# A change to a kernel

A Trainium2 kernel in raw Bass. Each change is traced through the code before it is run; then its result is given, and at the end why.

## The inputs

From the reference program:

~~~python
D_MODEL = 1024
BATCH = 1
SEQ = 512
DEPTH = 1
D_MIX = D_MODEL
D_ATT = D_MIX // 2
D_HYENA = D_MIX - D_ATT
DIFF_HEAD_DIM = 64
V_HEAD_DIM = 2 * DIFF_HEAD_DIM
N_DIFF_HEADS = D_ATT // V_HEAD_DIM
N_HYENA_GROUPS = 8
HYENA_GROUP_DIM = D_HYENA // N_HYENA_GROUPS
D_IN = 3 * D_ATT + 3 * D_HYENA
HYENA_SHORT_CONV = 3
HYENA_EMB_DIM = 33
HYENA_FILTER_ORDER = 64
HYENA_DECAY_TARGET = 1e-2
HYENA_FAST_DECAY = 0.3
HYENA_SLOW_DECAY = 1.5
D_FF = 2816
REL_BUCKETS = 32
REL_MAX_DIST = 128
Q_BLOCK = 128
RMS_EPS = 1e-6
kernel_name = "hymba_diffattn_hyena_macaron_encoder"
F32 = jnp.float32
_drawn_inputs = setup_inputs
def setup_inputs(seed: int = 0) -> dict:
    key = jax.random.key(seed)
    ks = iter(jax.random.split(key, 48))
    def nrm(shape, scale):
        return jax.random.normal(next(ks), shape, F32) * scale
    def gain(shape):
        return 1.0 + nrm(shape, 0.02)
    D, L, FO, E = D_MODEL, DEPTH, HYENA_FILTER_ORDER, HYENA_EMB_DIM
    return {
        "x": nrm((BATCH, SEQ, D), 1.0),
        "rel_bias": nrm((REL_BUCKETS, N_DIFF_HEADS), 0.2),
        "ffn1_norm": gain((L, D)),
        "ffn1_w_gate": nrm((L, D, D_FF), D ** -0.5),
        "ffn1_w_up": nrm((L, D, D_FF), D ** -0.5),
        "ffn1_w_down": nrm((L, D_FF, D), D_FF ** -0.5),
        "mix_norm": gain((L, D)),
        "w_in": nrm((L, D, D_IN), D ** -0.5),
        "lambda_q1": nrm((L, DIFF_HEAD_DIM), 0.1),
        "lambda_k1": nrm((L, DIFF_HEAD_DIM), 0.1),
        "lambda_q2": nrm((L, DIFF_HEAD_DIM), 0.1),
        "lambda_k2": nrm((L, DIFF_HEAD_DIM), 0.1),
        "diff_subln": gain((L, V_HEAD_DIM)),
        "hy_conv_w": nrm((L, HYENA_SHORT_CONV, 3 * D_HYENA), HYENA_SHORT_CONV ** -0.5),
        "hy_conv_b": nrm((L, 3 * D_HYENA), 0.02),
        "hy_f_w1": nrm((L, E, FO), E ** -0.5),
        "hy_f_b1": nrm((L, FO), 0.02),
        "hy_f_w2": nrm((L, FO, FO), FO ** -0.5),
        "hy_f_b2": nrm((L, FO), 0.02),
        "hy_f_w3": nrm((L, FO, FO), FO ** -0.5),
        "hy_f_b3": nrm((L, FO), 0.02),
        "hy_f_w4": nrm((L, FO, 2 * D_HYENA), FO ** -0.5),
        "hy_f_freq": gain((L, FO)),
        "hy_bias": nrm((L, D_HYENA), 1.0),
        "hy_out_norm": gain((L, D_HYENA)),
        "w_out": nrm((L, D_MIX, D), D_MIX ** -0.5),
        "ffn2_norm": gain((L, D)),
        "ffn2_w_gate": nrm((L, D, D_FF), D ** -0.5),
        "ffn2_w_up": nrm((L, D, D_FF), D ** -0.5),
        "ffn2_w_down": nrm((L, D_FF, D), D_FF ** -0.5),
        "final_norm": gain((D,)),
    }
def setup_inputs(seed=0):
    import zlib
    import numpy as np
    out = dict(_drawn_inputs(seed))
    spreads = {}
    factors = {'ffn1_norm': 4.617,
     'lambda_k1': 8.0,
     'lambda_q2': 8.0,
     'diff_subln': 7.276,
     'hy_conv_b': 2.856,
     'hy_f_b1': 3.487,
     'hy_f_b2': 3.319,
     'hy_f_b3': 2.706,
     'hy_f_freq': 5.004,
     'hy_out_norm': 5.692,
     'ffn2_norm': 8.0,
     'final_norm': 2.777}
    for name, (base, spread) in spreads.items():
        noise = np.random.default_rng([zlib.crc32(name.encode()), seed]).standard_normal(out[name].shape)
        drawn = base * np.exp(spread * noise) if base else spread * noise
        out[name] = __import__('jax').numpy.asarray(drawn.astype(out[name].dtype))
    for name, factor in factors.items():
        out[name] = (out[name] * factor).astype(out[name].dtype)
    return out
~~~

## The kernel

This version passes the check below. Parts that the changes do not touch are left out, as marked.

~~~python
from contextlib import ExitStack
import math
import numpy as np
import concourse.bass as bass
from concourse import mybir
F32 = mybir.dt.float32
F32R = mybir.dt.float32r
ALU = mybir.AluOpType
ACT = mybir.ActivationFunctionType
AX = mybir.AxisListType
P = 128
D = 1024
S = 512
FF = 2816
KD = D // P
NF = FF // P
NT = S // P
HEADS = 4
DK = 64
NG = 4
# ... lines 21 to 33 left out
N_MIX = N_DOWN1 + 3 * KD
N_OUT = N_MIX + 6 * HEADS
N_FF2 = N_OUT + KD
# ... lines 37 to 47 stand in the diff
COLS = {}
_at = 0
for _name, _n in (("ffn1_norm", KD), ("mix_norm", KD), ("ffn2_norm", KD), ("final_norm", KD),
# ... lines 51 to 58 left out
def build(nc, a, out):
    ctx = ExitStack()
    with ctx:
        def sem(name):
            return ctx.enter_context(nc.semaphore(name))
# ... lines 64 to 66 left out
        def place(name, shape, dt=F32, at=None):
            size = 4 * int(np.prod(shape[1:]))
            if at is None:
                at = top[0]
                top[0] += (size + 31) // 32 * 32
            t = nc.alloc_sbuf_tensor_at(name, shape, dt, offset=at)
            return t, at
        resid, _ = place("resid", [P, KD, S])
        x_hi, x_hi_at = place("x_hi", [P, KD, S], F32R)
        x_lo, x_lo_at = place("x_lo", [P, KD, S], F32R)
        raw, _ = place("raw", [P, RAW, 8, P])
        w_hi, _ = place("w_hi", [P, SPLIT, 8, P], F32R)
        w_lo, _ = place("w_lo", [P, SPLIT, 8, P], F32R)
        ident, _ = place("ident", [P, P])
        ones, _ = place("ones", [P, P])
        halves, _ = place("halves", [P, P])
        cols, _ = place("cols", [P, NCOLS])
        eps, _ = place("eps", [P, 1])
        rinv, _ = place("rinv", [P, S])
        ssq, _ = place("ssq", [P, S])
        lam_in, _ = place("lam_in", [P, 4, DK])
        lam, _ = place("lam", [P, 8])
        mix_r, _ = place("mix_r", [P, 48])
        soft, _ = place("soft", [P, 8])
        mlp_c, _ = place("mlp_c", [FO, 4])
        cos_t, _ = place("cos_t", [P, NT, FQ])
        sin_t, _ = place("sin_t", [P, NT, FQ])
        cos_i, _ = place("cos_i", [P, 2, S])
        sin_i, _ = place("sin_i", [P, 2, S])
        act3, _ = place("act3", [FO, S])
        silu, silu_at = place("silu", [P, 2, S])
        mlp_u, tmp2_at = place("mlp_u", [FO, S])
        mlp_k, _ = place("mlp_k", [FO, S])
        _, vec_at = place("vec_room", [P, 2, S])
        hid_at = top[0]
        h_hi, _ = place("h_hi", [P, NF, S], F32R)
        h_lo, _ = place("h_lo", [P, NF, S], F32R)
# ... lines 104 to 107 left out
        hdiff, _ = place("hdiff", [P, NT, S])
# ... lines 109 to 111 left out
        k_t, _ = place("k_t", [P, S])
        v_t, _ = place("v_t", [P, S])
        v_nat, _ = place("v_nat", [P, NT, P])
        attn, attn_at = place("attn", [P, NT, S])
        attn_t, attn_t_at = place("attn_t", [P, NT, S])
        att_o, att_o_at = place("att_o", [P, HEADS, S])
        zpad, _ = place("zpad", [P, 3, 520])
        x0c, _ = place("x0c", [P, NG, S])
        vx, _ = place("vx", [P, NG, S])
        vx_nat, vx_nat_at = place("vx_nat", [P, NT, S])
        assert top[0] <= end
        sq, _ = place("sq", [P, 2, S], at=silu_at)
        logit, _ = place("logit", [P, 2, S], at=silu_at)
        prob, _ = place("prob", [P, 2, S], at=tmp2_at)
        conv, _ = place("conv", [P, 2, S], at=vec_at)
        vec, _ = place("vec", [HEADS, 2 * S], at=vec_at)
        decay, _ = place("decay", [P, NT, S], at=attn_at)
        decay_b, _ = place("decay_b", [P, S], at=attn_t_at)
        w4, _ = place("w4", [FO, 2 * D_HY], at=att_o_at)
        spec_p, _ = place("spec_p", [P, NT, S], at=attn_at)
        spec_q, _ = place("spec_q", [P, NT, S], at=attn_t_at)
        prod, _ = place("prod", [P, 8, S], at=hsum_at)
        sig, _ = place("sig", [P, 4, S], at=x_lo_at)
        even, _ = place("even", [P, 4, S], at=x_hi_at)
        row0, _ = place("row0", [1, 2, S], at=silu_at)
        hy_o, _ = place("hy_o", [P, NG, S], at=hsum_at + 4 * NT * S)
        kern_p, _ = place("kern_p", [P, NT, S], at=x_hi_at + 4 * 4 * S)
        kern_q, _ = place("kern_q", [P, NT, S], at=x_lo_at + 4 * 4 * S)
        x_nat, _ = place("x_nat", [P, NT, D], at=hid_at)
        late_at = hid_at + 4 * (2 * NF - 7) * S
        z_t, _ = place("z_t", [EMB, S], at=late_at)
        w1, _ = place("w1", [EMB, FO], at=late_at + 4 * S)
        w2, _ = place("w2", [FO, FO], at=late_at + 4 * (S + FO))
        act_a, _ = place("act_a", [FO, 2, S], at=late_at + 4 * 2 * S)
        w3, _ = place("w3", [FO, FO], at=late_at + 4 * 4 * S)
        rel, _ = place("rel", [BUCKETS, HEADS], at=late_at + 4 * (4 * S + FO))
        onehot, _ = place("onehot", [BUCKETS, 2 * S], at=late_at + 4 * 5 * S)
        ma_hi, _ = place("ma_hi", [P, HEADS, S], F32R, at=q_t_at)
        ma_lo, _ = place("ma_lo", [P, HEADS, S], F32R, at=tmp2_at)
        mh_hi, _ = place("mh_hi", [P, NG, S], F32R, at=attn_at)
        mh_lo, _ = place("mh_lo", [P, NG, S], F32R, at=attn_t_at)
        squares, _ = place("squares", [P, HEADS, S], at=x_hi_at)
        squares_h, _ = place("squares_h", [P, NG, S], at=x_lo_at)
        x_fin, _ = place("x_fin", [P, KD, S], at=x_lo_at)
        o_nat, _ = place("o_nat", [P, NT, D], at=x_hi_at)
        rcol, _ = place("rcol", [P, 8], at=silu_at)
        bank = [ctx.enter_context(nc.psum_tensor(f"bank{i}", [P, S], F32)) for i in range(8)]
        vec_dram = nc.dram_tensor("vec_dram", [HEADS, 2 * S], F32, kind="Internal").ap()
        raw_landed = [sem(f"raw_landed{i}") for i in range(RAW)]
        w_hi_made, w_split, w_used = sem("w_hi_made"), sem("w_split"), sem("w_used")
        x_landed = [sem(f"x_landed{k}") for k in range(4)]
        gain_landed = sem("gain_landed")
        ident_landed, cols_landed, mlp_landed, lam_landed, dft_landed, late_landed, filt_landed = (
            sem(n) for n in ("ident_landed", "cols_landed", "mlp_landed", "lam_landed",
                             "dft_landed", "late_landed", "filt_landed"))
        vec_stored, stored = sem("vec_stored"), sem("stored")
        bias_landed = [sem(f"bias_landed{i}") for i in range(2)]
        consts_set, halves_zero, pads_set = sem("consts_set"), sem("halves_zero"), sem("pads_set")
        x_turned, resid_set, resid_sq, ssq_added, x_hi_made, x_split = (
            sem(n) for n in ("x_turned", "resid_set", "resid_sq", "ssq_added", "x_hi_made", "x_split"))
        ssq_summed, root_made, rinv_made = sem("ssq_summed"), sem("root_made"), sem("rinv_made")
        gate_scaled, gate_act, up_scaled, h_made, h_hi_made, h_split = (
            sem(n) for n in ("gate_scaled", "gate_act", "up_scaled", "h_made", "h_hi_made", "h_split"))
        mlp_sum, mlp_arg, mlp_act, vec_sum, vec_set = (
            sem(n) for n in ("mlp_sum", "mlp_arg", "mlp_act", "vec_sum", "vec_set"))
        lam_dot, lam_exp = sem("lam_dot"), sem("lam_exp")
        filt_sum, filt_read, filt_set = sem("filt_sum"), sem("filt_read"), sem("filt_set")
        proj_read, score_sum, logit_set, max_set, prob_set, attn_set = (
            sem(n) for n in ("proj_read", "score_sum", "logit_set", "max_set", "prob_set", "attn_set"))
        v_turned, v_set, attn_turned, attn_t_set, pv_sum, att_o_set = (
# ... lines 182 to 187 stand in the diff
        mix_wide = sem("mix_wide")
        mix_sq, mix_col_sum, mix_root, mix_inv, mix_spread, mix_scaled, mix_hi_made, mix_split = (
            sem(n) for n in ("mix_sq", "mix_col_sum", "mix_root", "mix_inv", "mix_spread", "mix_scaled",
                             "mix_hi_made", "mix_split"))
        fin_set, fin_turned, fin_nat_even, col_sum, col_root, out_scaled = (
            sem(n) for n in ("fin_set", "fin_turned", "fin_nat_even", "col_sum", "col_root", "out_scaled"))
        fin_nat_odd = sem("fin_nat_odd")
        dve_chain = sem("dve_chain")
        def wait(eng, s, count):
            if not (isinstance(count, int) and count <= 0):
                eng.wait_ge(s, count)
# ... lines 199 to 205 left out
        N_STAGE = [0, N_DOWN1, N_OUT, N_DOWN2]
# ... lines 207 to 209 left out
        def _(sp):
            def load(src, kb, n0, stride=0, i=0):
                slot = n0 % RAW
                wait(sp, w_split, number(n0 - RAW + 1, stride, i))
# ... lines 214 to 216 left out
                sp.dma_start(dst, src).then_inc(raw_landed[slot], 16)
            def others():
                sp.dma_start(z_t[:], a["c_z"]).then_inc(mlp_landed, 16)
                sp.dma_start(w1[:], a["hy_f_w1"][0]).then_inc(mlp_landed, 16)
                with nc.allow_non_contiguous_dma(reason="columns of constants"):
# ... lines 222 to 225 left out
                    for name, key in (("mix_norm", "mix_norm"), ("ffn2_norm", "ffn2_norm"),
                                      ("conv_b", "hy_conv_b"), ("hy_bias", "hy_bias"), ("hy_out_norm", "hy_out_norm"),
                                      ("subln", "diff_subln")):
                        src = a[key].rearrange("o (k p) -> p (o k)", p=P)
                        sp.dma_start(cols[:, COLS[name]:COLS[name] + src.shape[1]], src).then_inc(cols_landed, 16)
# ... lines 231 to 276 left out
            for t in range(NT):
                wait(sp, out_scaled, t + 1)
# ... lines 279 to 281 left out
        def _(pool):
# ... lines 283 to 289 left out
            def squares(s):
                wait(pool, ssq_summed, s)
                nc.gpsimd.memset(ssq[:], 0.0).then_inc(ssq_added, 1)
                with pool.Fori(0, KD // 2) as i:
                    for b in range(2):
                        pool.wait_ge(resid_sq, number(KD * s + b + 1, 2, i))
                        pool.wait_ge(ssq_added, number((KD + 1) * s + b + 1, 2, i))
                        nc.gpsimd.tensor_tensor(ssq[:], ssq[:], sq[:, b, :], ALU.add).then_inc(ssq_added, 1)
# ... lines 298 to 303 left out
            nc.gpsimd.memset(zpad[:], 0.0).then_inc(pads_set, 1)
            for h in range(HEADS):
# ... lines 306 to 311 stand in the diff
        def _(act):
            act.dma_start(ident[:], a["c_ident"]).then_inc(ident_landed, 16)
# ... lines 314 to 316 left out
            def split(kb, n0, stride=0, i=0):
                slot, half = n0 % RAW, n0 % SPLIT
                act.wait_ge(raw_landed[slot], number(16 * (n0 // RAW + 1), 16 * stride // RAW, i))
                wait(act, w_used, number(n0 - SPLIT + 1, stride, i))
                nc.scalar.copy(w_hi[:, half, 0:kb, :], raw[:, slot, 0:kb, :]).then_inc(w_hi_made, 1)
            def resid_block(s, j, stride=0, i=0):
                at = number(j, stride, i)
                act.wait_ge(resid_set, number(KD * s + j + 1, stride, i))
                wait(act, ssq_added, number((KD + 1) * s + j, stride, i))
# ... lines 326 to 335 left out
            def gate_up(ffn, n_first, i, first=False):
                for b in range(2):
# ... lines 338 to 346 left out
                    wait(act, h_made, number(f0 - 1, 2, i))
# ... lines 348 to 375 left out
            def exps(h, qb):
                for c in range(2):
                    n = 2 * (NT * h + qb) + c
                    act.wait_ge(max_set, n + 1)
                    wait(act, attn_set, NT * h + qb)
                    nc.scalar.activation(prob[:, c, :], logit[:, c, :], ACT.Exp, bias=soft[:, c:c + 1],
                                         scale=-1.0, accum_out=soft[:, 2 + c:3 + c]).then_inc(prob_set, 1)
            def tap(h, m):
                act.wait_ge(proj_read, 6 * h + 3 + m + 1)
                if m:
                    wait(act, vx_set, h)
# ... lines 387 to 393 left out
            def attended(h):
                for kt in range(NT):
                    act.wait_ge(attn_turned, NT * h + kt + 1)
                    nc.scalar.copy(attn_t[:, kt, :], bank[4 + kt % 2][:]).then_inc(attn_t_set, 1)
                act.wait_ge(pv_sum, h + 1)
                nc.scalar.copy(att_o[:, h, :].rearrange("p (t q) -> p t q", t=NT), back_to_front(bank[6][:])).then_inc(att_o_set, 1)
            for h in range(HEADS):
# ... lines 401 to 409 left out
                split(8, n + 2)
                if h:
                    turned_values(h - 1)
                    attended(h - 1)
                split(8, n + 3)
                act.wait_ge(v_turned, h + 1)
                nc.scalar.copy(v_nat[:], bank[7][:].rearrange("p (t c) -> p t c", t=NT)).then_inc(v_set, 1)
                split(8, n + 4)
                exps(h, 0)
                split(8, n + 5)
                exps(h, 1)
                tap(h, 0)
                split(8, n + 6)
                exps(h, 2)
                tap(h, 1)
            def mix_square(k):
                act.wait_ge(att_o_set if k < 4 else hy_o_set, k % 4 + 1)
                src, dst = (att_o, squares) if k < 4 else (hy_o, squares_h)
                nc.scalar.activation(dst[:, k % 4, :], src[:, k % 4, :], ACT.Square).then_inc(mix_sq, 1)
# ... lines 429 to 435 stand in the diff
                act.wait_ge(mix_inv, 3)
                few = mix_r[:, 16 + 8 * g:24 + 8 * g]
                nc.scalar.copy(squares_h[:, g, :].rearrange("p (c w) -> p c w", w=64),
                               bass.AP(few.tensor, few.offset, [few.ap[0], [1, 8], [0, 64]])).then_inc(mix_wide, 1)
            def mix_hi(k):
                act.wait_ge(mix_scaled, k + 1)
                dst, gain = (ma_hi[:, k, :], col("subln")) if k < 4 else (mh_hi[:, k - 4, :], col("hy_out_norm", k - 4))
                src = att_o[:, k, :] if k < 4 else hy_o[:, k - 4, :]
                nc.scalar.activation(dst, src, ACT.Copy, scale=gain).then_inc(mix_hi_made, 1)
            exps(3, 3)
            tap(3, 2)
            def kernel_even(k):
                act.wait_ge(kern_sum, k + 1)
                nc.scalar.copy(sig[:, k, :], bank[2 * (k % 2)][:]).then_inc(kern_even, 1)
            def forward_even(f):
                for k in range(2):
                    act.wait_ge(dft_sum, 4 * f + 2 * k + 1)
                    nc.scalar.copy(even[:, 2 * f + k, :], bank[FORWARD_BANKS[f][2 * k]][:]).then_inc(spec_even, 1)
            split(8, N_OUT + 1)
            kernel_even(0)
            for k in range(3):
                mix_square(k)
# ... lines 458 to 484 stand in the diff
                        resid_block(2, 2 * pair)
                        resid_block(2, 2 * pair + 1)
# ... lines 487 to 498 left out
        def _(dve):
            links = [0]
            def link(ins):
                links[0] += 1
                ins.then_inc(dve_chain, 1)
                dve.wait_ge(dve_chain, links[0])
            def split(kb, n0, stride=0, i=0):
                slot, half = n0 % RAW, n0 % SPLIT
                dve.wait_ge(w_hi_made, number(n0 + 1, stride, i))
                nc.vector.tensor_tensor(w_lo[:, half, 0:kb, :], raw[:, slot, 0:kb, :],
                                        w_hi[:, half, 0:kb, :].bitcast(F32), ALU.subtract).then_inc(w_split, 1)
            def resid_add(s, j, stride=0, i=0):
                at = number(j, stride, i)
                per = PER_BLOCK[s]
                if s == 2:
                    dve.wait_ge(w_used, N_OUT + OUT_DONE[j // 2] + 1)
# ... lines 515 to 518 left out
                if s == 2:
                    ins = nc.vector.tensor_tensor(resid[:, at, :], resid[:, at, :], acc, ALU.add)
                else:
                    ins = nc.vector.scalar_tensor_tensor(resid[:, at, :], acc, 0.5, resid[:, at, :], ALU.mult, ALU.add)
                ins.then_inc(resid_set, 1)
            def resid_split(s, j, stride=0, i=0):
                at = number(j, stride, i)
                dve.wait_ge(x_hi_made, number(KD * s + j + 1, stride, i))
                nc.vector.scalar_tensor_tensor(x_lo[:, at, :], resid[:, at, :], cols[:, bass.ds(at + COLS[GAIN[s]], 1)],
                                               x_hi[:, at, :].bitcast(F32), ALU.mult, ALU.subtract).then_inc(x_split, 1)
# ... lines 529 to 619 left out
            def project(h, m, dst):
                n = 6 * h + m
                dve.wait_ge(w_used, N_MIX + n + 1)
                src, r = bank[n % 2][:], rinv[:]
                if m == 0:
                    src, r = (x.rearrange("p (t q) -> p t q", t=NT) for x in (src, r))
                    dst = back_to_front(dst)
                nc.vector.tensor_tensor(dst, src, r, ALU.mult).then_inc(proj_read, 1)
            def filters(t):
# ... lines 629 to 633 left out
                nc.vector.tensor_tensor(back, b, decay_b[:] if t == 0 else decay[:, t, :], ALU.mult).then_inc(filt_read, 1)
                dve.wait_ge(filt_read, 2 * t + 2)
                nc.vector.tensor_tensor(hsum[:, t, :], hdiff[:, t, :], back, ALU.add).then_inc(filt_set, 1)
                nc.vector.tensor_tensor(hdiff[:, t, :], hdiff[:, t, :], back, ALU.subtract).then_inc(filt_set, 1)
            def logits(h, qb):
                if qb == 0:
                    dve.wait_ge(bias_landed[h % 2], 16 * (h // 2 + 1))
                for c in range(2):
                    n = 2 * (NT * h + qb) + c
                    dve.wait_ge(score_sum, n + 1)
                    wait(dve, prob_set, n - 1)
                    near = bias[:, h % 2, (NT - 1 - qb) * P:(NT - 1 - qb) * P + S]
                    nc.vector.scalar_tensor_tensor(logit[:, c, :], bank[2 + c][:], -(DK ** -0.5), near,
                                                   ALU.mult, ALU.subtract).then_inc(logit_set, 1)
# ... lines 648 to 651 left out
            def combine(h, qb):
# ... lines 653 to 658 left out
                nc.vector.scalar_tensor_tensor(attn[:, qb, :], prob[:, 0, :], soft[:, 4:5], prob[:, 1, :],
                                               ALU.mult, ALU.add).then_inc(attn_set, 1)
# ... lines 661 to 665 left out
            def values(h):
                taps(h, 2)
                nc.vector.tensor_tensor(vx[:, h, :], conv[:, 0, :], conv[:, 1, :], ALU.mult).then_inc(vx_set, 1)
            dve.wait_ge(pads_set, 1)
            for h in range(HEADS):
# ... lines 671 to 681 left out
                split(8, n + 2)
                project(h, 0, q_t[:])
                split(8, n + 3)
# ... lines 685 to 688 left out
                project(h, 1, k_t[:])
                project(h, 2, v_t[:])
                logits(h, 0)
                split(8, n + 4)
                combine(h, 0)
                logits(h, 1)
                split(8, n + 5)
                project(h, 3, zpad[:, 0, 1:S + 1])
                combine(h, 1)
                taps(h, 0)
                logits(h, 2)
                split(8, n + 6)
# ... lines 701 to 708 stand in the diff
                at, n = ((0, 12), (12, 4), (16, 32))[part]
                dve.wait_ge(mix_root, part + 1)
                nc.vector.reciprocal(mix_r[:, at:at + n], mix_r[:, at:at + n]).then_inc(mix_inv, 1)
            def mix_scale(k):
                dve.wait_ge(mix_spread, k + 1)
                dst = att_o[:, k, :] if k < 4 else hy_o[:, k - 4, :]
                nc.vector.scalar_tensor_tensor(dst, dst, (1.0 - LAMBDA_INIT) if k < 4 else 1.0, bank[MIX_BANK[k]][:],
                                               ALU.mult, ALU.mult).then_inc(mix_scaled, 1)
            def mix_lo(k):
                dve.wait_ge(mix_hi_made, k + 1)
                src, hi, lo, gain = ((att_o[:, k, :], ma_hi[:, k, :], ma_lo[:, k, :], col("subln")) if k < 4 else
                                     (hy_o[:, k - 4, :], mh_hi[:, k - 4, :], mh_lo[:, k - 4, :], col("hy_out_norm", k - 4)))
# ... lines 721 to 726 stand in the diff
                                                    bank[LONG_BANKS[g]][:].rearrange("p (r m) -> p m r", r=2),
                                                    ALU.mult, ALU.add))
                nc.vector.tensor_tensor(hy_o[:, g, :], hy_o[:, g, :], x0c[:, g, :], ALU.mult).then_inc(hy_o_set, 1)
            def kernel_spectrum(k):
                dve.wait_ge(kern_even, k + 1)
                f = k % 2
                evens, odd = sig[:, k, :], bank[2 * f + 1]
                dst = kern_p if k < 2 else kern_q
                nc.vector.tensor_tensor(dst[:, f, :], evens, odd[:], ALU.add)
                x, y = (evens, odd[:]) if k < 2 else (odd[:], evens)
                ins = nc.vector.tensor_tensor(dst[:, 2 + f, :], x, y, ALU.subtract)
                if k == 2:
                    link(ins)
                    ins = nc.vector.tensor_copy(kern_q[0:1, 2, :], odd[0:1, :])
                ins.then_inc(kern_set, 1)
            kernel_spectrum(0)
            split(8, N_OUT + 1)
# ... lines 744 to 753 stand in the diff
            mix_invert(1)
            mix_scale(3)
            mix_lo(3)
            dve.wait_ge(kern_set, 5)
            def mult(dst, x, y):
                return nc.vector.tensor_tensor(dst, x, y, ALU.mult)
            for f in range(2):
                cos_even, sin_even = even[:, 2 * f, :], even[:, 2 * f + 1, :]
                cos_odd, sin_odd = (bank[FORWARD_BANKS[f][k]] for k in (1, 3))
                near_a, far_a, near_b, far_b = (sig[:, i, :] for i in range(4))
                near_p, far_p, near_q, far_q = kern_p[:, f, :], kern_p[:, 2 + f, :], kern_q[:, f, :], kern_q[:, 2 + f, :]
                dve.wait_ge(spec_even, 2 * f + 1)
                dve.wait_ge(dft_sum, 4 * f + 2)
                nc.vector.tensor_tensor(near_a, cos_even, cos_odd[:], ALU.add)
# ... lines 768 to 773 stand in the diff
                    link(ins)
                    nc.vector.tensor_copy(sig[0:1, 2, :], even[0:1, 1, :])
# ... lines 776 to 793 stand in the diff
                    link(ins)
                    nc.vector.tensor_copy(sig[0:1, 0, :], prod[0:1, 0, :])
                    ins = nc.vector.tensor_copy(sig[0:1, 1, :], prod[0:1, 2, :])
# ... lines 797 to 826 stand in the diff
                        for j in (2 * pair, 2 * pair + 1):
                            resid_add(2, j)
# ... lines 829 to 836 left out
            link(nc.vector.reciprocal(rcol[:, 4:8], rcol[:, 0:4]))
# ... lines 838 to 843 left out
            for t in range(NT):
                nc.vector.tensor_scalar(o_nat[:, t, :], o_nat[:, t, :], rcol[:, 4 + t:5 + t], None, ALU.mult).then_inc(out_scaled, 1)
        @block.tensor
        def _(pe):
            def tile(dst, operand, n0, stride=0, i=0, first=True, last=True, ready=None):
                half = n0 % SPLIT
                pe.wait_ge(w_split, number(n0 + 1, stride, i))
# ... lines 851 to 863 left out
            def gate_up(ffn, n_first, i, first=False, other=None):
                for b in range(2):
                    f0 = NF * ffn + b
                    n = n_first + 2 * b
                    wait(pe, h_split, number(f0 - 1, 2, i))
# ... lines 869 to 874 left out
            def down(s, i, first=False):
                for j in range(4):
                    pe.wait_ge(resid_set, number(KD * s + j - 1, 4, i))
# ... lines 878 to 881 left out
            def mlp(k):
                src = (z_t[:], act_a[:, 0, :], act_a[:, 1, :])[k]
                if k == 0:
                    pe.wait_ge(mlp_landed, 16 * 8)
                wait(pe, mlp_act, k)
                nc.tensor.matmul(bank[6][0:FO, :], (w1, w2, w3)[k][:], src, start=True, stop=True).then_inc(mlp_sum, 1)
            pe.wait_ge(ident_landed, 16)
            for j in range(KD):
                if j % 2 == 0:
                    pe.wait_ge(x_landed[j // 2], 16)
                wait(pe, resid_set, j - 3)
# ... lines 893 to 907 left out
            def project(h, m):
                n = 6 * h + m
                wait(pe, proj_read, n - 1)
                tile(bank[n % 2][:], x_ops, N_MIX + n, ready=(x_split, KD) if n == 0 else None)
            def scores(h, qb):
                for c in range(2):
                    wait(pe, logit_set, 2 * (NT * h + qb) + c - 1)
# ... lines 915 to 919 left out
            def turn_values(h):
                pe.wait_ge(vx_set, h + 1)
                pe.wait_ge(v_set, min(h + 1, HEADS))
# ... lines 923 to 925 left out
            def attend(h):
                pe.wait_ge(attn_set, NT * (h + 1))
                def turn(kt):
                    wait(pe, attn_t_set, NT * h + kt - 1)
# ... lines 930 to 935 left out
                wait(pe, att_o_set, h)
                for kt in range(NT):
                    pe.wait_ge(attn_t_set, NT * h + kt + 1)
# ... lines 939 to 942 left out
            for h in range(HEADS):
# ... lines 944 to 947 left out
                if h == 0:
                    pe.wait_ge(filt_landed, 16 * 3)
                    pe.wait_ge(root_made, 2)
                    for t in range(NT):
                        wait(pe, filt_read, 2 * (t - 1))
# ... lines 953 to 959 left out
                pe.wait_ge(proj_read, 6 * h + 2)
                scores(h, 0)
                pe.wait_ge(proj_read, 6 * h + 3)
                wait(pe, vx_nat_set, h)
                wait(pe, filt_read, 2 * NT)
# ... lines 965 to 967 left out
                project(h, 3)
                scores(h, 1)
                project(h, 4)
                scores(h, 2)
                project(h, 5)
                scores(h, 3)
            def col_sums(k):
                pe.wait_ge(mix_sq, k + 1)
                for t in range(NT):
                    if k < 4:
                        ins = nc.tensor.matmul(bank[7][:, 4 * k + t:4 * k + t + 1], squares[:, k, t * P:(t + 1) * P], ones[:, 0:1],
# ... lines 979 to 985 stand in the diff
                if k < 4:
# ... lines 987 to 999 stand in the diff
                        cs = mix_r[:, 4 * k + t:4 * k + t + 1].to_broadcast([P, P])
                    else:
                        cs = squares_h[:, k - 4, t * P:(t + 1) * P]
                    ins = nc.tensor.matmul(dst[:, t * P:(t + 1) * P], cs, ident[:], start=True, stop=True)
                ins.then_inc(mix_spread, 1)
            pe.wait_ge(dft_landed, 16 * 4)
            pe.wait_ge(filt_set, 2 * NT)
            def kernel_sums(k):
# ... lines 1008 to 1017 stand in the diff
            for h in range(3):
# ... lines 1019 to 1032 stand in the diff
            ins.then_inc(kern_sum, 1)
            pe.wait_ge(vx_nat_set, NG)
            col_sums(3)
# ... lines 1036 to 1041 stand in the diff
                                               start=t == 0, stop=t == 1)
                    ins.then_inc(dft_sum, 1)
                    if between and k == 2:
# ... lines 1045 to 1051 stand in the diff
                                                   spec[:, 2 * f + parity, g * P:(g + 1) * P],
                                                   table[:, f, parity * FQ:(parity + 1) * FQ],
                                                   start=(f, k, parity) == (0, 0, 0), stop=(f, k, parity) == (1, 1, 1))
                        if f == 1 and k == 1:
                            ins.then_inc(long_sum, 1)
            forward(0, between=lambda: spread(3))
            pe.wait_ge(mix_scaled, HEADS)
# ... lines 1059 to 1074 stand in the diff
                    ins = nc.tensor.matmul(dst, w_lo[:, half, 2 * k + jj, :], hi[:, k, :], start=False,
# ... lines 1076 to 1095 stand in the diff
            down(3, 0, first=True)
            down(3, 1)
            pe.wait_ge(resid_set, 4 * KD)
# ... lines 1099 to 1160 left out
~~~

## The check

Each version is built for the chip and then run in the instruction-level simulator with its race detector on. The run must end, and the outputs must be finite and agree with the reference within bounds. A version can fail by a data race, a semaphore race, a deadlock, NaN or inf, wrong values, a read of memory that it has not written, or a refusal by the build. The simulator fills memory that was never written with NaN and refuses most reads of bytes that still belong to an earlier tile.

## Change 1, to the kernel above

~~~diff
--- before.py
+++ after.py
@@ -37,11 +37,11 @@
 N_DOWN2 = N_FF2 + 2 * NF
 N_END = N_DOWN2 + 3 * KD
 assert all(n % RAW == 0 for n in (N_DOWN1, N_MIX, N_OUT, N_FF2, N_DOWN2, N_END))
-MIX_BANK = (4, 5, 4, 3, 1, 4, 5, 1)
+MIX_BANK = (4, 5, 4, 3, 5, 4, 5, 4)
 X_BANKS = (3, 4, 5, 6)
-OUT_TILES = [(0, 0), (0, 1), (1, 0), (1, 1), (0, 2), (1, 2), (0, 3), (1, 3)]
+OUT_TILES = [(0, 0), (0, 1), (0, 2), (1, 0), (1, 1), (1, 2), (0, 3), (1, 3)]
 OUT_DONE = [OUT_TILES.index((1, pair)) for pair in range(4)]
-OUT_BANKS = [(2, 3), (6, 7), (4, 5), (2, 3)]
+OUT_BANKS = [(3, 6), (2, 7), (0, 1), (4, 5)]
 FQ = S // 2
 FORWARD_BANKS = [(0, 1, 4, 5), (6, 7, 3, 2)]
 LONG_BANKS = (0, 1, 4, 5)
@@ -182,6 +182,8 @@
             sem(n) for n in ("v_turned", "v_set", "attn_turned", "attn_t_set", "pv_sum", "att_o_set"))
         tap_set, conv_set, vx_set, vx_turned, vx_nat_set = (
             sem(n) for n in ("tap_set", "conv_set", "vx_set", "vx_turned", "vx_nat_set"))
+        prod_set, prod_read, spec_q_set, pool_chain = (
+            sem(n) for n in ("prod_set", "prod_read", "spec_q_set", "pool_chain"))
         kern_even, spec_even = sem("kern_even"), sem("spec_even")
         kern_sum, kern_set, dft_sum, spec_read, spec_set, long_sum, hy_o_set = (
             sem(n) for n in ("kern_sum", "kern_set", "dft_sum", "spec_read", "spec_set", "long_sum", "hy_o_set"))
@@ -306,6 +308,34 @@
                 wait(pool, logit_set, 2 * NT * (h - 1))
                 toeplitz = bass.AP(vec_dram.tensor, vec_dram.offset + h * 2 * S, [[1, P], [1, bias_w]])
                 pool.dma_start(bias[:, h % 2, :], toeplitz).then_inc(bias_landed[h % 2], 16)
+            def own(ins):
+                chain[0] += 1
+                ins.then_inc(pool_chain, 1)
+                pool.wait_ge(pool_chain, chain[0])
+            chain = [0]
+            add_or_mult = nc.gpsimd.tensor_tensor
+            for f in range(2):
+                pool.wait_ge(prod_set, 2 * f + 1)
+                if f == 0:
+                    add_or_mult(row0[:, 0, :], sig[0:1, 2, :], kern_q[0:1, 2, :], ALU.mult)
+                    own(add_or_mult(row0[:, 1, :], sig[0:1, 3, :], kern_q[0:1, 0, :], ALU.mult))
+                    own(add_or_mult(row0[:, 0, :], row0[:, 0, :], row0[:, 1, :], ALU.add))
+                near, far = even[:, 2 * f, :], even[:, 2 * f + 1, :]
+                add_or_mult(near, prod[:, 4, :], prod[:, 5, :], ALU.add)
+                ins = add_or_mult(far, prod[:, 6, :], prod[:, 7, :], ALU.add)
+                ins.then_inc(prod_read, 1)
+                pool.wait_ge(prod_read, 2 * f + 1)
+                if f == 0:
+                    pool.wait_ge(prod_set, 2)
+                    add_or_mult(row0[:, 1, :], prod[0:1, 1, :], prod[0:1, 3, :], ALU.subtract).then_inc(prod_read, 1)
+                add_or_mult(spec_q[:, 2 * f, :], near, far, ALU.subtract)
+                ins = add_or_mult(spec_q[:, 2 * f + 1, :], near, far, ALU.add)
+                if f == 0:
+                    own(ins)
+                    pool.wait_ge(prod_read, 2)
+                    nc.gpsimd.tensor_copy(spec_q[0:1, 0, :], row0[:, 1, :])
+                    ins = nc.gpsimd.tensor_copy(spec_q[0:1, 1, :], row0[:, 0, :])
+                ins.then_inc(spec_q_set, 1)
             squares(2)
             squares(3)
         @block.scalar
@@ -429,7 +459,7 @@
             def mix_rms(part):
                 act.wait_ge(mix_col_sum, (3, 4, 8)[part])
                 at, n = ((0, 12), (12, 4), (16, 32))[part]
-                src = bank[0][:, 0:n] if part == 2 else bank[7][:, at:at + n]
+                src = bank[4][:, 0:n] if part == 2 else bank[7][:, at:at + n]
                 nc.scalar.activation(mix_r[:, at:at + n], src, ACT.Sqrt, bias=eps[:],
                                      scale=1.0 / (64 if part == 2 else P)).then_inc(mix_root, 1)
             def mix_widen(g):
@@ -458,27 +488,28 @@
             kernel_even(1)
             mix_rms(0)
             kernel_even(2)
+            attended(3)
+            mix_square(3)
             mix_hi(0)
             mix_hi(1)
-            attended(3)
-            mix_hi(2)
-            mix_square(3)
             turned_values(3)
             kernel_even(3)
+            mix_hi(2)
             mix_rms(1)
             forward_even(0)
             mix_hi(3)
             forward_even(1)
+            split(8, N_OUT + 2)
+            split(8, N_OUT + 3)
             for k in range(4, 8):
                 mix_square(k)
             mix_rms(2)
             for g in range(NG):
                 mix_widen(g)
-            split(8, N_OUT + 2)
+            split(8, N_OUT + 4)
             for k in range(4, 8):
                 mix_hi(k)
-            split(8, N_OUT + 3)
-            for n in range(3, KD):
+            for n in range(4, KD):
                 split(8, N_OUT + n + 1)
                 for pair in range(4):
                     if n == (OUT_DONE[pair] + 1 if pair < 3 else KD - 1):
@@ -701,8 +732,8 @@
                 project(h, 4, zpad[:, 1, 1:S + 1])
                 combine(h, 2)
                 taps(h, 1)
+            project(3, 5, zpad[:, 2, 1:S + 1])
             logits(3, 3)
-            project(3, 5, zpad[:, 2, 1:S + 1])
             combine(3, 3)
             values(3)
             def mix_invert(part):
@@ -721,6 +752,8 @@
                 nc.vector.scalar_tensor_tensor(lo, src, gain, hi.bitcast(F32), ALU.mult, ALU.subtract).then_inc(mix_split, 1)
             def long_out(g):
                 dve.wait_ge(long_sum, g + 1)
+                if g == 0:
+                    dve.wait_ge(prod_read, 3)
                 by_parity = "p (m r) -> p m r"
                 link(nc.vector.scalar_tensor_tensor(hy_o[:, g, :].rearrange(by_parity, r=2), vx[:, g, :].rearrange(by_parity, r=2),
                                                     col("hy_bias", g),
@@ -744,10 +777,12 @@
             kernel_spectrum(1)
             mix_invert(0)
             kernel_spectrum(2)
-            for k in range(3):
+            for k in range(2):
                 mix_scale(k)
                 mix_lo(k)
             kernel_spectrum(3)
+            mix_scale(2)
+            mix_lo(2)
             dve.wait_ge(kern_sum, 5)
             dve.wait_ge(kern_set, 4)
             nc.vector.tensor_copy(kern_q[0:1, 0, :], bank[6][0:1, :]).then_inc(kern_set, 1)
@@ -768,6 +803,8 @@
                 nc.vector.tensor_tensor(far_a, cos_even, cos_odd[:], ALU.subtract)
                 dve.wait_ge(spec_even, 2 * f + 2)
                 dve.wait_ge(dft_sum, 4 * f + 4)
+                if f:
+                    dve.wait_ge(prod_read, 2)
                 nc.vector.tensor_tensor(near_b, sin_even, sin_odd[:], ALU.add)
                 ins = nc.vector.tensor_tensor(far_b, sin_odd[:], sin_even, ALU.subtract)
                 if f == 0:
@@ -776,18 +813,15 @@
                     ins = nc.vector.tensor_copy(sig[0:1, 3, :], sin_odd[0:1, :])
                 ins.then_inc(spec_read, 1)
                 dve.wait_ge(spec_read, f + 1)
+                mult(prod[:, 4, :], near_a, near_q)
+                mult(prod[:, 5, :], near_b, near_p)
+                mult(prod[:, 6, :], far_a, far_q)
+                mult(prod[:, 7, :], far_b, far_p).then_inc(prod_set, 1)
                 mult(prod[:, 0, :], near_a, near_p)
                 mult(prod[:, 1, :], near_b, near_q)
                 mult(prod[:, 2, :], far_a, far_p)
-                ins = mult(prod[:, 3, :], far_b, far_q)
-                if f == 0:
-                    mult(row0[:, 0, :], sig[0:1, 2, :], kern_q[0:1, 2, :])
-                    ins = mult(row0[:, 1, :], sig[0:1, 3, :], kern_q[0:1, 0, :])
-                link(ins)
-                mult(prod[:, 4, :], near_a, near_q)
-                mult(prod[:, 5, :], near_b, near_p)
-                mult(prod[:, 6, :], far_a, far_q)
-                link(mult(prod[:, 7, :], far_b, far_p))
+                mult(prod[:, 3, :], far_b, far_q).then_inc(prod_set, 1)
+                dve.wait_ge(prod_set, 2 * f + 2)
                 nc.vector.tensor_tensor(near_a, prod[:, 0, :], prod[:, 1, :], ALU.subtract)
                 ins = nc.vector.tensor_tensor(far_a, prod[:, 2, :], prod[:, 3, :], ALU.subtract)
                 if f == 0:
@@ -797,30 +831,22 @@
                 link(ins)
                 nc.vector.tensor_tensor(spec_p[:, 2 * f, :], near_a, far_a, ALU.add)
                 nc.vector.tensor_tensor(spec_p[:, 2 * f + 1, :], near_a, far_a, ALU.subtract).then_inc(spec_set, 1)
-                nc.vector.tensor_tensor(near_b, prod[:, 4, :], prod[:, 5, :], ALU.add)
-                link(nc.vector.tensor_tensor(far_b, prod[:, 6, :], prod[:, 7, :], ALU.add))
-                nc.vector.tensor_tensor(spec_q[:, 2 * f, :], near_b, far_b, ALU.subtract)
-                ins = nc.vector.tensor_tensor(spec_q[:, 2 * f + 1, :], near_b, far_b, ALU.add)
-                if f == 0:
-                    link(ins)
-                    nc.vector.tensor_tensor(spec_q[0:1, 0, :], prod[0:1, 1, :], prod[0:1, 3, :], ALU.subtract)
-                    ins = nc.vector.tensor_tensor(spec_q[0:1, 1, :], row0[:, 0, :], row0[:, 1, :], ALU.add)
-                ins.then_inc(spec_set, 1)
-                dve.wait_ge(spec_set, 2 * f + 2)
+                dve.wait_ge(spec_set, f + 1)
+            split(8, N_OUT + 2)
             for g in range(NG):
                 long_out(g)
+            split(8, N_OUT + 3)
             mix_invert(2)
             mix_scale(4)
             mix_scale(5)
-            split(8, N_OUT + 2)
             mix_lo(4)
             mix_scale(6)
             mix_lo(5)
             mix_scale(7)
             mix_lo(6)
             mix_lo(7)
-            split(8, N_OUT + 3)
-            for n in range(3, KD):
+            split(8, N_OUT + 4)
+            for n in range(4, KD):
                 split(8, N_OUT + n + 1)
                 for pair in range(4):
                     if n == (OUT_DONE[pair] + 1 if pair < 3 else KD - 1):
@@ -979,7 +1005,7 @@
                                                start=True, stop=True)
                     else:
                         at = 8 * (k - 4) + 2 * t
-                        ins = nc.tensor.matmul(bank[0][:, at:at + 2], squares_h[:, k - 4, t * P:(t + 1) * P],
+                        ins = nc.tensor.matmul(bank[4][:, at:at + 2], squares_h[:, k - 4, t * P:(t + 1) * P],
                                                halves[:, 0:P:64], start=True, stop=True)
                 ins.then_inc(mix_col_sum, 1)
             def spread(k):
@@ -987,13 +1013,14 @@
                     pe.wait_ge(mix_inv, 1 if k < 3 else 2)
                     if k == 2:
                         pe.wait_ge(mix_scaled, 1)
-                    pe.wait_ge(attn_t_set, NT * 3)
+                    pe.wait_ge(attn_t_set, NT * HEADS)
                     if k == 3:
                         pe.wait_ge(kern_set, 4)
                 else:
                     pe.wait_ge(mix_wide, k - 3)
-                    pe.wait_ge(hy_o_set, min(k - 2, 4))
-                    wait(pe, mix_scaled, k - 2 if k == 7 else 0)
+                    pe.wait_ge(mix_root, 3)
+                    if k > 5:
+                        pe.wait_ge(mix_scaled, k - 1)
                 dst = bank[MIX_BANK[k]]
                 for t in range(NT):
                     if k < 4:
@@ -1008,10 +1035,11 @@
                 f = k % 2
                 table, filt = (cos_t, hsum) if k < 2 else (sin_t, hdiff)
                 for t in range(NT):
+                    if k == 0 and t % 2 == 0:
+                        pe.wait_ge(proj_read, 6 * HEADS - 1 + t // 2)
                     ins = nc.tensor.matmul(bank[2 * f + t // 2][:], table[:, t, f * P:(f + 1) * P], filt[:, t, :],
                                            start=t % 2 == 0, stop=t % 2 == 1)
                 ins.then_inc(kern_sum, 1)
-            pe.wait_ge(proj_read, 6 * HEADS)
             kernel_sums(0)
             pe.wait_ge(logit_set, 2 * NT * HEADS)
             kernel_sums(1)
@@ -1019,14 +1047,14 @@
                 col_sums(h)
             pe.wait_ge(kern_set, 1)
             kernel_sums(2)
-            for h in range(3):
-                spread(h)
-            pe.wait_ge(mix_scaled, 3)
             attend(3)
+            spread(0)
+            spread(1)
             pe.wait_ge(mix_root, 1)
             turn_values(3)
             pe.wait_ge(kern_set, 2)
             kernel_sums(3)
+            spread(2)
             pe.wait_ge(att_o_set, HEADS)
             for t in range(2):
                 ins = nc.tensor.matmul(bank[6][0:1, :], sin_t[:, t, 0:1], hsum[:, t, :], start=t == 0, stop=t == 1)
@@ -1036,6 +1064,8 @@
             pe.wait_ge(kern_set, 3)
             def forward(f, between=None):
                 for k, table in enumerate((cos_t, cos_t, sin_t, sin_t)):
+                    if f == 0 and k == 2:
+                        pe.wait_ge(mix_scaled, 3)
                     for t in range(2):
                         tb = 2 * (k % 2) + t
                         ins = nc.tensor.matmul(bank[FORWARD_BANKS[f][k]][:], table[:, tb, f * P:(f + 1) * P], vx_nat[:, tb, :],
@@ -1045,7 +1075,7 @@
                         between()
             def inverse(f):
                 for k, (spec, table) in enumerate(((spec_p, cos_i), (spec_q, sin_i))):
-                    pe.wait_ge(spec_set, 2 * f + k + 1)
+                    pe.wait_ge((spec_set, spec_q_set)[k], f + 1)
                     for g in range(NG):
                         for parity in range(2):
                             ins = nc.tensor.matmul(bank[LONG_BANKS[g]][:, parity * FQ:(parity + 1) * FQ],
@@ -1059,16 +1089,13 @@
             pe.wait_ge(mix_root, 2)
             pe.wait_ge(kern_set, 5)
             forward(1)
-            inverse(0)
-            inverse(1)
-            pe.wait_ge(spec_read, 2)
             def out_half(n, jj):
                 part, pair = OUT_TILES[n]
                 hi, lo = ((ma_hi, ma_lo), (mh_hi, mh_lo))[part]
                 half = n % SPLIT
                 dst = bank[OUT_BANKS[pair][jj]][:]
                 for k in range(4):
-                    if n == (0, 2)[part]:
+                    if n == (0, 3)[part]:
                         pe.wait_ge(mix_split, 4 * part + k + 1)
                     nc.tensor.matmul(dst, w_hi[:, half, 2 * k + jj, :], hi[:, k, :], start=part == 0 and k == 0, stop=False)
                     nc.tensor.matmul(dst, w_hi[:, half, 2 * k + jj, :], lo[:, k, :], start=False, stop=False)
@@ -1076,20 +1103,33 @@
                                            stop=part == 1 and k == 3)
                 if jj:
                     ins.then_inc(w_used, 1)
-            for n in range(KD):
+            pe.wait_ge(w_split, N_OUT + 1)
+            pe.wait_ge(spec_even, 4)
+            out_half(0, 0)
+            out_half(0, 1)
+            inverse(0)
+            pe.wait_ge(w_split, N_OUT + 2)
+            pe.wait_ge(spec_read, 2)
+            out_half(1, 0)
+            inverse(1)
+            out_half(1, 1)
+            pe.wait_ge(w_split, N_OUT + 3)
+            pe.wait_ge(hy_o_set, 1)
+            out_half(2, 0)
+            pe.wait_ge(hy_o_set, 3)
+            for k in range(4, 8):
+                col_sums(k)
+            pe.wait_ge(hy_o_set, 4)
+            out_half(2, 1)
+            for k in range(4, 8):
+                spread(k)
+            for n in range(3, KD):
                 pe.wait_ge(w_split, N_OUT + n + 1)
-                if n == 4:
+                if n == 6:
                     pe.wait_ge(mix_scaled, 8)
-                if n == 6:
-                    pe.wait_ge(resid_set, 2 * KD + 4)
                 out_half(n, 0)
-                if n == 0:
-                    for k in range(4, 8):
-                        col_sums(k)
                 out_half(n, 1)
-                if n == 0:
-                    for k in range(4, 8):
-                        spread(k)
+            pe.wait_ge(resid_set, 2 * KD + 6)
             gate_up(1, N_FF2, 0, first=True)
             with pe.Fori(1, NF // 2) as i:
                 gate_up(1, N_FF2, i)
~~~

### Trace

1. Hunks in order.
 - Constants: `MIX_BANK` entries 4 and 7 become 5 and 4. `OUT_TILES` is reordered. `OUT_BANKS` becomes (3,6),(2,7),(0,1),(4,5).
 - New semaphores `prod_set`, `prod_read`, `spec_q_set`, `pool_chain`.
 - Pool gains the `spec_q` and `row0` work, using `even`, `prod`, `sig`, `kern_q`.
 - ACT: part 2 of `mix_rms` reads bank 4; `attended(3)` and `mix_square(3)` move up, `mix_hi(2)` moves down; two weight splits come earlier, one more follows `mix_widen`, loop from 4.
 - DVE: `project(3, 5)` precedes `logits(3, 3)`; `long_out` gains a wait; `mix_scale(2)` and `mix_lo(2)` move; the spectrum loop sheds the q half; splits move.
 - PE: column sums go to bank 4, `spread` waits change, `kernel_sums(0)` has split waits, `attend(3)` moves, `forward` and `inverse` waits change, output tiles interleave with the inverse transform.

2. `kernel_sums(0)`: t=0 waits `proj_read` 23, t=2 waits 24. `project` uses bank n%2, so count 23 is n=22 in bank 0 and count 24 is n=23 in bank 1. t=0,1 write bank 0 and t=2,3 bank 1. Each bank is released by its own reader. Moving `project(3, 5)` up needs only its tile, and PE issues `project(5)` before `scores(h, 3)`, so no cycle forms.

3. Do `attend(3)` and the spreads collide in banks 4 and 5? Transposes go to bank 4+kt%2. `spread(0)` (bank 4) and `spread(1)` (bank 5) wait `attn_t_set` 16, after ACT's last copy. `spread(2)` reuses bank 4 after `mix_scaled` 1. In `forward(0)`, k=0,1 use banks 0 and 1 after `kern_set` 3; k=2,3 use banks 4 and 5 behind the new `mix_scaled` 3. `spread(3)` takes bank 3 after `kern_set` 4. Closed.

4. Does this order deadlock? ACT runs `kernel_even(2)`, `attended(3)`, `mix_square(3)`, `mix_hi(0)`, `mix_hi(1)`, `turned_values(3)`, `kernel_even(3)`, `mix_hi(2)`. PE supplies `kernel_sums(2)`, `attend(3)`, two spreads, `turn_values(3)`, `kernel_sums(3)`, `spread(2)`. DVE runs `kernel_spectrum(2)`, scales 0 and 1, `kernel_spectrum(3)`, scale 2. `mix_hi(1)` needs scale 1, which needs `spread(1)`, already issued; `mix_hi(2)` needs `spread(2)`, and `kernel_even(3)` precedes it on ACT. Later `mix_rms(1)` needs `col_sums(3)`, which needs `mix_sq` 4 and `vx_nat_set` 4, both earlier on ACT. No cycle.

5. Pool f=0. DVE increments `prod_set` to 1 after prod 4..7 and 2 after prod 0..3; f=1 gives 3 and 4. Pool waits 1, then 2 for prod 1 and 3, then 3. `prod_read` goes 1 (sums), 2 (`row0` difference), 3 (f=1 sums); Pool waits `2 * f + 1`, that is 1 and 3. All counts match, with one incrementing engine each.

6. Are the Pool's own dependencies held? The Trainium skill's GPSIMD page says the cores are not mutually ordered, but core k keeps its own partitions. Each step reads the partitions it writes. `own` waits after the second `row0` product, after the add, and after the full `spec_q` writes; `prod_read` waits cover `near`, `far` and `row0[:, 1, :]`. An instruction completes only when all cores have done it, each after its previous one.

7. Are the values the same? Old `spec_q[0:1, 0]` was prod1−prod3, now `row0[:, 1]`. Old `spec_q[0:1, 1]` was the sum of the two `row0` products, now `row0[:, 0]`. The four products and both sums match elementwise.

8. Overwrites of Pool inputs. Pool writes `even[2f]` and `even[2f+1]`; DVE's last reads of them are behind `spec_read`, before `prod_set`. `forward_even(1)` writes slots 2,3 only, and f=1 Pool work waits `prod_set` 3. Pool reads `sig` 2,3 at f=0 and DVE rewrites them at f=1 after `prod_read` 2, which also covers prod 1,3,4..7. The row copy into `sig[0:1, 0, :]` touches a slot Pool does not read.

9. `row0` shares `silu_at` with `logit`. The last `exps` precedes `spec_even` on ACT, which DVE awaits before `prod_set`. `hy_o` starts at `hsum_at + 4 * NT * S`, bytes of prod 4..7. Could `long_out(0)` overwrite them while Pool reads? It waits `prod_read` 3. `squares_h` over `sig` follows `hy_o_set`. `spec_q` over `attn_t` follows `attend(3)`. Pool operands are all SBUF and legal.

10. Output tiles and banks. Tile 0 writes 3 and 6, the even results of `forward(1)`, after `spec_even` 4. Bank 3's `mix_scale(3)` read is behind `mix_scaled` 4, bank 6's single-row read behind `kern_set` 5. Tile 1 writes 2 and 7 after `spec_read` 2. Tile 2 writes bank 0 after `hy_o_set` 1 and bank 1 after 4. The inverse uses 0,1,4,5; its interrupted accumulation keeps its bits, because per the Trainium skill's PSUM page `first_mm` clears only its own bank, and the tiles between use 3, 6 and 2.

11. Bank 4 column sums follow `hy_o_set` 3, the read of `LONG_BANKS[2]`. `spread(4)` in bank 5 follows `hy_o_set` 4; `spread(5)` in bank 4 follows `mix_root` 3; `spread(6)` waits `mix_scaled` 5 (scale 4, bank 5); `spread(7)` waits 6 (scale 5, bank 4). Tile 6 in banks 4 and 5 waits `mix_scaled` 8.

12. Splits. The value of `SPLIT` is left out; with two slots, the tightest choice, ACT's tile 2 split needs tile 0 used, tile 3's needs tile 1, tile 4's needs tile 2, all issued on PE before anything depending on those splits. DVE's tile 2 split precedes `long_out`; tile 3's split follows it, and PE's `inverse(1)` and `out_half(1, 1)` need neither. `mix_hi(4)` sits after tile 4's split, and tile 2 precedes the spreads. No cycle.

13. `OUT_DONE` is 3,4,5,7; loop trips 4,5,6,7 consume pairs 0,1,2,3. Every part-0 tile precedes its part-1 tile, so start and stop hold. Tile 3 is the first part-1 tile and carries the `mix_split` 5..8 waits. The FFN2 start waits `resid_set` 2*KD+6, freeing 3,6,2,7,0,1; only 4 and 5 remain pending. The passing code left its pending banks 4,5 and 2,3 to the existing readiness waits, so its first gate banks lie among 0,1,6,7, all freed here. The `w_out` load order and the bank choice in `resid_add` are in left-out lines; nothing printed contradicts `OUT_TILES` and `OUT_BANKS`.

14. Weighing: no printed step leaves an unordered access, an unmet count or a changed value. The riskiest new access is `hy_o` over prod 4..7 while Pool reads them, closed by `dve.wait_ge(prod_read, 3)`; next is tile 0 in banks 3 and 6, closed by `spec_even` 4. The forecast is a pass, with residual risk in the hidden weight loads and gate banks.

Verdict before the run: it passes the check (chance of passing: 83 in 100).

### Result

The version passed the check.

## Why change 1 passed

A near version failed with a data race:

~~~text
RaceCondition: Single-core race (core 0)
WRITE(row0_105) without proper synchronization with prior op READ(ma_lo_118) which is PE instruction #2431, but this WRITE is only synchronized with PE instructions through #2409.
Prior Instruction I-4905 :  PE Matmult out=[dt.float32@bank6_set:[[512, 128], [1, 512]]] in=[dt.float32r@ma_lo_118_set:[[2048, 128], [1, 512]], dt.float32r@w_hi_53_set+128:[[2048, 128], [1, 128]]] start_tensor_calc=False stop_tensor_calc=False tile_size=(128, 128) tile_position=(0, 0) 
[cut]
~~~

From that version to this one:

~~~diff
--- before.py
+++ after.py
@@ -134,5 +134,5 @@
         sig, _ = place("sig", [P, 4, S], at=x_lo_at)
         even, _ = place("even", [P, 4, S], at=x_hi_at)
-        row0, _ = place("row0", [1, 3, S], at=silu_at)
+        row0, _ = place("row0", [1, 2, S], at=silu_at)
         hy_o, _ = place("hy_o", [P, NG, S], at=hsum_at + 4 * NT * S)
         kern_p, _ = place("kern_p", [P, NT, S], at=x_hi_at + 4 * 4 * S)
@@ -328,5 +328,5 @@
                 if f == 0:
                     pool.wait_ge(prod_set, 2)
-                    add_or_mult(row0[:, 2, :], prod[0:1, 1, :], prod[0:1, 3, :], ALU.subtract).then_inc(prod_read, 1)
+                    add_or_mult(row0[:, 1, :], prod[0:1, 1, :], prod[0:1, 3, :], ALU.subtract).then_inc(prod_read, 1)
                 add_or_mult(spec_q[:, 2 * f, :], near, far, ALU.subtract)
                 ins = add_or_mult(spec_q[:, 2 * f + 1, :], near, far, ALU.add)
@@ -334,5 +334,5 @@
                     own(ins)
                     pool.wait_ge(prod_read, 2)
-                    nc.gpsimd.tensor_copy(spec_q[0:1, 0, :], row0[:, 2, :])
+                    nc.gpsimd.tensor_copy(spec_q[0:1, 0, :], row0[:, 1, :])
                     ins = nc.gpsimd.tensor_copy(spec_q[0:1, 1, :], row0[:, 0, :])
                 ins.then_inc(spec_q_set, 1)
@@ -1117,4 +1117,5 @@
             pe.wait_ge(hy_o_set, 1)
             out_half(2, 0)
+            pe.wait_ge(hy_o_set, 3)
             for k in range(4, 8):
                 col_sums(k)
~~~

The fragile place is the space behind the new Pool scratch. `silu` is `[P, 2, S]` float32, 4096 bytes per partition, and `tmp2_at` starts right after it. `row0` sits at `silu_at` and `ma_lo` at `tmp2_at`. In this version `row0` is `[1, 2, S]` and ends exactly at `tmp2_at`.

The near version had `[1, 3, S]`, and Pool wrote `row0[:, 2, :]`. Those 2048 bytes on partition 0 are `ma_lo[0:1, 0, :]`. The message names that pair: a write of `row0` against a PE read of `ma_lo` by a matmul into `bank6`, the second bank of `OUT_BANKS[0] = (3, 6)`, so tile 0's second half. Pool's waits on `prod_set` and `prod_read` do not order it behind that matmul.

The passing code puts the difference into `row0[:, 1, :]`. The second product and the sum end in `own(...)`, so slot 1's old value has been read. Then `pool.wait_ge(prod_read, 2)` orders the copy into `spec_q`.

The diff also adds `pe.wait_ge(hy_o_set, 3)` before the column sums. They write bank 4, which `long_out(2)` reads as `LONG_BANKS[2]`. The message does not report that pair; the change to `row0` alone removes the reported one.

The deciding rule comes from the layout in the code: an alias must fit inside space that is dead, or be ordered with every user of the bytes it shares with the neighbour. The message confirms the overlap. The other orderings rest on the printed waits.

On a chip. No chip run of this version is shown, and a pass in the simulator leaves that open.

The trace in hindsight. The forecast was right. Steps 5 to 9 carried it, with steps 10 and 11 for the banks. Step 9 checked `row0` only against `logit` and never added up its size: 2 slots of 2048 bytes end at `tmp2_at`, where `ma_lo` begins. That is the risk the near version met.

Step 10 is false in "the tiles between use 3, 6 and 2": both halves of tile 0 precede `inverse(0)`, and only `out_half(1, 0)` on bank 2 stands between the two inverse calls.

Step 13's "first gate banks lie among 0,1,6,7" was a guess from left-out lines, as were the load order and the `resid_add` banks. The pass settles those doubts for the simulator.

To carry over. When a change adds scratch placed at another buffer's offset, compute its end in bytes and, if it runs into the next buffer, order its writes against the users of the bytes they share, as well as against the one it overlays.
